# A change to a kernel

A Trainium2 kernel in Tile for eight cores. Each change is traced through the code before it is run; then its result is given, and at the end why.

## The inputs

From the reference program:

~~~python
D_MODEL = 1024
BATCH = 1
SEQ = 256
DEPTH = 2
N_MIXERS = 2
CONV_WIDTH = 31
SSM_GROUP = 16
SSM_GROUPS = D_MODEL // SSM_GROUP
SSM_STATE = 64
DT_MIN = 1e-3
DT_MAX = 1e-1
D_FF_DENSE = 2816
N_EXPERTS = 8
TOP_K = 2
D_FF_EXPERT = 3584
NORM_EPS = 1e-6
N_CONV_LAYERS = (DEPTH + 1) // 2
N_SSM_LAYERS = DEPTH // 2
kernel_name = "hybrid_conformer_s5_moe_adaln"
F32 = jnp.float32
~~~

The reference program's inputs, by name, type and shape, before any split over the cores:

~~~text
x: bfloat16 [1, 256, 1024]
c: bfloat16 [1, 1024]
mod_w: bfloat16 [2, 1024, 6144]
mod_b: bfloat16 [2, 6144]
norm1_g: bfloat16 [2, 1024]
norm2_g: bfloat16 [2, 1024]
conv_w_pw1: bfloat16 [1, 1024, 2048]
conv_b_pw1: bfloat16 [1, 2048]
conv_w_dw: bfloat16 [1, 31, 1024]
conv_b_dw: bfloat16 [1, 1024]
conv_ln_g: bfloat16 [1, 1024]
conv_ln_b: bfloat16 [1, 1024]
conv_w_pw2: bfloat16 [1, 1024, 1024]
conv_b_pw2: bfloat16 [1, 1024]
ssm_a_re: bfloat16 [1, 64, 64]
ssm_a_im: bfloat16 [1, 64, 64]
ssm_log_dt: bfloat16 [1, 64]
ssm_b_re: bfloat16 [1, 64, 64, 16]
ssm_b_im: bfloat16 [1, 64, 64, 16]
ssm_c_re: bfloat16 [1, 64, 16, 64]
ssm_c_im: bfloat16 [1, 64, 16, 64]
ssm_d: bfloat16 [1, 1024]
ssm_w_glu: bfloat16 [1, 1024, 2048]
ssm_b_glu: bfloat16 [1, 2048]
ffn_w_gate: bfloat16 [1, 1024, 2816]
ffn_w_up: bfloat16 [1, 1024, 2816]
ffn_w_down: bfloat16 [1, 2816, 1024]
moe_w_router: bfloat16 [1, 1024, 8]
moe_b_router: bfloat16 [1, 8]
moe_w_gate: bfloat16 [1, 8, 1024, 3584]
moe_w_up: bfloat16 [1, 8, 1024, 3584]
moe_w_down: bfloat16 [1, 8, 3584, 1024]
final_norm_g: bfloat16 [1024]
~~~

## The kernel

This version passes the check below. Parts that the changes do not touch are left out, as marked.

~~~python
import math
import numpy as np
import ml_dtypes
from concourse import bass, mybir
ALL = ("core_a", "core_b", "hbm")
BF = mybir.dt.bfloat16
F32 = mybir.dt.float32
A = mybir.AluOpType
AF = mybir.ActivationFunctionType
AX = mybir.AxisListType
RG = [list(range(8))]
EPS = 1e-6
CH = 64
def input_shard_spec():
    return {
        "c": (None, ALL),
        "mod_w": (None, ALL, None),
        "conv_w_pw2": (None, None, ALL),
        "conv_w_dw": (None, None, ALL),
        "conv_b_dw": (None, ALL),
        "ffn_w_gate": (None, None, ALL),
        "ffn_w_up": (None, None, ALL),
# ... lines 23 to 55 left out
def kernel(tc, ins, outs):
    nc = tc.nc
    V, S, G, T = nc.vector, nc.scalar, nc.gpsimd, nc.tensor
# ... lines 59 to 63 left out
    with tc.sbuf_pool(name="keep", bufs=1) as keep, \
# ... lines 65 to 67 left out
        def bank(shape, dt=F32, name="pb"):
            return ps.tile(shape, dt, name=name, tag="b", bufs=4)
        def quad(shape, dt=F32, name="pq"):
            return ps.tile(shape, dt, name=name, tag="q", bufs=1)
# ... lines 72 to 74 left out
        ch = chain_cm.__enter__()
        def nodep(a, b):
            tc.declare_no_dep(a.ins, b.ins.name, reason="disjoint banks and columns")
        def kt(shape, dt, name):
            return keep.tile(shape, dt, name=name)
        def ct(shape, dt, name, tag=None):
            return ch.tile(shape, dt, name=name, tag=tag or name)
        def cb(shape, dt, name, tag=None):
            return chb.tile(shape, dt, name=name, tag=tag or name)
# ... lines 84 to 100 left out
        def ld(t, src):
            return nc.sync.dma_start(out=t, in_=src)
# ... lines 103 to 117 left out
        K = kt([128, 644], BF, "K")
# ... lines 119 to 121 left out
        VB = ct([112, 128], BF, "VB")
# ... lines 123 to 139 left out
        def ldt(t, src):
            d = nc.sync.dma_start(out=t, in_=src)
            cost, i = 0, len(recent)
            while i and cost < depth[0]:
                i -= 1
                cost += recent[i][1]
            if i:
                tc.add_manual_dep(d.ins, recent[i - 1][0].ins.name, mybir.DependencyInfo(
                    mybir.DependencyClass.Sync, mybir.DependencyReason.DATA), reason="bulk throttle")
            recent.append((d, 33 + math.prod(t.shape) * 2 / 360))
# ... lines 150 to 156 left out
        FB = ((0, 4), (4, 4), (8, 4), (12, 2))
        def load_gu(pool, e, q, which=(0, 1)):
            f0, fn = FB[q]
            for a in which:
                t = pool.tile([128, 8, 128 * fn], BF, name=f"w{a}{e}{q}")
                (gw, uw)[a][e, q] = t
                st = (16 if e else 4) // fn
                for k in range(0, 8, st):
                    ldt(t[:, k:k + st, :], (mgr, mur)[a][e][:, k:k + st, 128 * f0:128 * (f0 + fn)])
        def load_dn(pool, e, q):
            f0, fn = FB[q]
            dw_[e, q] = pool.tile([128, fn, 1024], BF, name=f"dn{e}{q}")
            for f in range(0, fn, 1 + e):
                if e:
                    ldt(dw_[e, q][:, f:f + 2, :], mdr[e][:, f0 + f:f0 + f + 2, :])
                else:
                    for h in range(2):
                        ldt(dw_[e, q][:, f, 512 * h:512 * h + 512], mdr[e][:, f0 + f, 512 * h:512 * h + 512])
# ... lines 175 to 191 left out
        def warm(n):
            for _ in range(n):
                T.matmul(pq[:, 3, 128:512].rearrange("p (a b) -> p a b", a=3), lhsT=zz[:],
                         rhs=zz[:].unsqueeze(1).to_broadcast([128, 3, 128]), start=True, stop=True, skip_group_check=True)
        KT = cb([128, 8, 128], BF, "KT")
# ... lines 197 to 201 left out
        def table(fn):
            S.activation(wrm[0:1, 1:2], wrm[0:1, 0:1], fn)
# ... lines 204 to 207 left out
        MG = ct([128, 9, 4], F32, "MG")
        dec = cb([128, 2, 4, 32], F32, "dec")
        AP_ = ct([128, 2, 9, 4], F32, "AP_")
        PHs = cb([128, 2, 4, 32], F32, "PHs")
        ang = ct([128, 4, 41, 4], F32, "ang")
        CT = ct([128, 3, 128], BF, "CT")
        ABm = ct([128, 2, 8, 128], BF, "ABm")
        bb = ct([128, 2, 4, 16], F32, "bb")
        WO = cb([128, 2, 8, 128], BF, "WO")
        WS = cb([128, 2, 8, 128], BF, "WS")
        MAGIC = 12582912.0
        TP = 2 * math.pi
        def reduce_angle(x, k):
            V.tensor_scalar(k, x, 1.0 / TP, MAGIC, A.mult, A.add)
            V.tensor_scalar(k, k, MAGIC, None, A.subtract)
            V.scalar_tensor_tensor(x, k, -TP, x, A.mult, A.add)
        def prep0a():
            sdt4 = ct([4, 128], BF, "sdt4")
            G.tensor_copy(sdt4[:].rearrange("i (g p) -> i g p", g=2), sdt[:].unsqueeze(2).to_broadcast([4, 2, 64]))
            pt = bank([128, 16], BF)
            T.transpose(pt[:, 0:8], sa[:], ident[0:8, 0:8])
            T.transpose(pt[:, 8:12], sdt4[:], ident[0:4, 0:4])
            prep0t.append(pt)
        prep0t = []
        def prep0b():
            S.activation(dt_, ldtT, AF.Exp)
            V.tensor_tensor(t0, dt_, lre, A.mult)
            V.tensor_tensor(MG[:], mult[:, 0:9].unsqueeze(2).to_broadcast([128, 9, 4]),
                            t0.unsqueeze(1).to_broadcast([128, 9, 4]), A.mult)
            S.activation(MG[:], MG[:], AF.Exp)
        def prep1a():
            V.tensor_tensor(th_, dt_, lim, A.mult)
            reduce_angle(th_, thk)
            V.tensor_tensor(ang[:, 0], mult.unsqueeze(2).to_broadcast([128, 41, 4]),
                            th_.unsqueeze(1).to_broadcast([128, 41, 4]), A.mult)
            reduce_angle(ang[:, 0], ang[:, 1])
            V.tensor_scalar(ang[:, 0], ang[:, 0], 3.1415925, -3.1415925, A.min, A.max)
            V.scalar_tensor_tensor(ang[:, 1], ang[:, 0], -1.0, ang[:, 0], A.mult, A.max)
            V.tensor_scalar(ang[:, 1], ang[:, 1], -1.0, math.pi / 2, A.mult, A.add)
        def prep1b():
            S.activation(ang[:, 2:4], ang[:, 0:2], AF.Sin)
            for part in range(2):
                V.tensor_tensor(AP_[:, part], MG[:], ang[:, 3 - part, 0:9, :], A.mult)
        def prep1c():
            for part in range(2):
                V.tensor_copy(PHs[:, part], ang[:, 3 - part, 9:41, :].rearrange("p j i -> p i j"))
            V.tensor_copy(dec[:], MG[:, 8, :].unsqueeze(1).unsqueeze(3).to_broadcast([128, 2, 4, 32]))
            V.memset(dec[:, :, :, 0:1], 0.0)
        ff = ct([128, 8, 4], F32, "ff")
        def prep2a():
            den, rden, t1, t2 = (ff[:, i, :] for i in (0, 1, 5, 6))
            V.tensor_tensor(t1, lre, lre, A.mult)
            V.tensor_tensor(t2, lim, lim, A.mult)
            V.tensor_tensor(den, t1, t2, A.add)
            V.reciprocal(rden, den)
# ... lines 263 to 298 left out
        def prep3a():
            for part in range(2):
                for g in range(2):
                    G.tensor_scalar(cm[:, part, g, :], sC[:, part, :], msk[:, g:g + 1], None, A.mult)
        def prep3c():
            pc = bank([128, 2, 128], BF)
            for part in range(2):
                T.transpose(pc[:, part, :], cm[:, part].rearrange("p g q -> p (g q)"), ident)
            V.tensor_copy(CT[:, 0:2, :], pc[:])
            V.tensor_scalar(CT[:, 2, :], pc[:, 1, :], -1.0, None, A.mult)
# ... lines 309 to 322 left out
        def prep5(part, steps=(0, 1, 2)):
            for h in range(2):
# ... lines 325 to 331 left out
                else:
                    S.activation(WS[:, part, 4 * h:4 * h + 4, :], pw_[:], AF.Copy)
            if part == 0 or 2 not in steps:
                return
            pk = bank([128, 8, 32])
            for i in range(4):
                sl = slice(32 * i, 32 * i + 32)
                for m in range(8):
                    T.matmul(pk[sl, m, :], lhsT=ABm[:, 0, m, sl], rhs=CT[:, 0, sl], start=True, stop=False,
                             tile_position=(0, 32 * i))
                    T.matmul(pk[sl, m, :], lhsT=ABm[:, 1, m, sl], rhs=CT[:, 2, sl], start=False, stop=True,
                             tile_position=(0, 32 * i))
            for i in range(4):
                sl = slice(32 * i, 32 * i + 32)
                S.activation(KT[sl, :, sl], pk[sl, :, :], AF.Copy)
        with tc.collective(replica_groups=RG, shared_outs=[d[:] for d in dsts], sems=21) as cc:
            nsem = [0]
            def send(dst, src, pat, rearr=False):
                sem = cc.sems[nsem[0]]
                nsem[0] += 1
                kw = {"rearrange": pat} if rearr else {"repeat": pat}
                inc = cc.remote_dma_broadcast_einops(dst[:], src, remote_sem=sem, **kw)
                return sem, inc, dst
            def recv(h):
                cc.wait_inc(h[0], h[1], acquire=[h[2][:]])
            AGP = "R p f -> S p R f"
# ... lines 358 to 370 left out
            def modmm(w, n, name):
                pm = bank([128, n, 2])
                for j in range(n):
                    firstmm.append(T.matmul(pm[:, j, :], lhsT=w[:, 128 * j:128 * j + 128], rhs=hl[:], start=True, stop=True))
                r = ct([128, n], F32, name)
                V.tensor_reduce(r[:], pm[:], AX.X, A.add)
                return r
            def modsum(dst, o, n, base, name):
                t = ct([128, n], F32, name)
                V.tensor_reduce(t[:], dst[:].rearrange("p r f -> p f r"), AX.X, A.add)
                V.tensor_tensor(M[:, base:base + n], t[:], vb[:, base:base + n], A.add)
            def rbias():
                prb = bank([128, 8])
                T.matmul(prb[:], lhsT=ones[0:1, :], rhs=br[:], start=True, stop=False)
                for q in range(2):
                    for k in range(8):
                        T.matmul(prb[:], lhsT=sh4[:, k, q:q + 1].to_broadcast([128, 128]), rhs=wr[:, k, :], start=False, stop=q == 1 and k == 7)
                V.tensor_copy(rb[:], prb[:])
            rb = kt([128, 8], F32, "rb")
            s5w = cb([128, 6, 256], F32, "s5w")
            M = kt([128, 96], F32, "M")
# ... lines 392 to 401 left out
            tc.add_manual_dep(w1_dma[0].ins, firstmm[0].ins.name, mybir.DependencyInfo(
# ... lines 403 to 410 left out
            def rsq(src, name, pool=ch, scale=1.0 / 1024, between=None):
                r = pool.tile([128, 2, 2], F32, name=name)
                S.activation(r[:, 0, :], src, AF.Sqrt, bias=eps[:, 0:1], scale=scale)
                if between:
                    between()
                V.reciprocal(r[:, 1, :], r[:, 0, :])
                return r[:, 1, :]
# ... lines 418 to 425 left out
            def taps(eng, ks):
                for k in ks:
                    if eng is S:
                        S.activation(dg[:, k, :], ident, AF.Copy, scale=dw[:, k:k + 1])
                    else:
                        eng.tensor_scalar(dg[:, k, :], ident, dw[:, k:k + 1], None, A.mult)
            xn = ct([128, 2, 1024], BF, "xn")
            def small_copies():
                table(AF.Tanh)
                V.tensor_scalar(dw[:], pd[:, 0:31], 0.5, None, A.mult)
                V.tensor_copy(vb[:], pvb[:])
# ... lines 437 to 497 left out
            ia = S.activation(th[:], pa[1], AF.Tanh, bias=hvo[:, 0:1], scale=0.5)
            nodep(V.tensor_scalar(aa[:], pa[0], vo[:, 4:5], None, A.add), ia)
            V.scalar_tensor_tensor(up[:, 30:286], th[:], 1.0, aa[:], A.add, A.mult)
            taps(S, (18, 19, 20, 21))
# ... lines 502 to 507 left out
            def modrest(js):
                for j in js:
                    w, o = (modB, 128 * j) if j < 32 else (modC[(j - 32) // 16], 128 * ((j - 32) % 16))
                    T.matmul(pm2[:, j, :], lhsT=w[:, o:o + 128], rhs=hl[:], start=True, stop=True)
# ... lines 512 to 549 left out
            MO = kt([128, 12], F32, "MO")
            motmp = ct([128, 14, 8], F32, "motmp", tag="vtmp")
            def own(lo, n):
                V.tensor_tensor(motmp[:, lo:lo + n, :], M[:, 8 * lo:8 * lo + 8 * n].rearrange("p (a d) -> p a d", d=8),
                                oh.unsqueeze(1).to_broadcast([128, n, 8]), A.mult)
                V.tensor_reduce(MO[:, lo:lo + n], motmp[:, lo:lo + n, :], AX.X, A.add)
# ... lines 556 to 594 left out
            def hilo(src, name):
                t = ct([128, 8, 2], BF, name)
                V.tensor_copy(t[:, :, 0], src)
                V.tensor_tensor(t[:, :, 1], src, t[:, :, 0], A.subtract)
                return t
# ... lines 600 to 607 left out
            for b in range(2):
                sl = slice(128 * b, 128 * b + 128)
                recv(h_e2[b])
                for k in range(8):
                    T.matmul(pp2[b][:], lhsT=w2[:, k, :], rhs=e2d[b][:, k, :], start=k == 0, stop=k == 7)
                V.scalar_tensor_tensor(h1[:, sl], pp2[b][:], MO[:, 2:3], h0b[:, sl], A.mult, A.add)
                V.tensor_scalar(hs2[:, sl], h1[:, sl], so[:, 0:1], None, A.mult)
                h_e3.append(send(e3d[b], hs2[:, sl], AGP))
            warm(6)
            sh4 = hilo(M[:, 72:80], "sh4hl")
            def stats(h, name, pool=ch):
                sq = pool.tile([128, 256], BF, name="sq" + name)
                S.activation(sq[:], h[:], AF.Square)
                p = bank([128, 2])
                for b in range(2):
                    T.matmul(p[:, b:b + 1], lhsT=sq[:, 128 * b:128 * b + 128], rhs=ones[:, 0:1], start=True, stop=True)
                st = pool.tile([128, 2], F32, name="st" + name)
                V.tensor_copy(st[:], p[:])
                return st
            def statsum(d, name, pool=ch):
                r = pool.tile([128, 2], F32, name="ssum" + name)
                V.tensor_reduce(r[:], d.rearrange("p r f -> p f r"), AX.X, A.add)
                return rsq(r[:], "rs" + name, pool)
            def bcast(rs):
                pb = bank([128, 256])
                for b in range(2):
                    T.transpose(pb[:, 128 * b:128 * b + 128], rs[:, b:b + 1].to_broadcast([128, 128]), idf[:])
                return pb
            st3 = stats(h1, "3")
            table(AF.Sqrt)
            h_s3 = send(s3d, st3[:], AGP)
            prep3c()
            prep1c()
            fb = ct([128, 3, 2], F32, "fb")
            pfb = bank([128, 3, 2, 2])
            FT = ((0, 128), (128, 128), (256, 96))
            for fi_, (f0, fn) in enumerate(FT):
                for a, w in ((0, wg), (1, wu)):
                    for k in range(8):
                        T.matmul(pfb[0:fn, fi_, a, :], lhsT=w[:, k, f0:f0 + fn], rhs=sh2[:, k, :],
                                 start=k == 0, stop=k == 7)
                    warm(1)
            V.tensor_reduce(fb[:, 0:2, :], pfb[:, 0:2], AX.X, A.add)
            V.tensor_reduce(fb[0:96, 2, :], pfb[0:96, 2], AX.X, A.add)
            prep4(0, G, 0)
            warm(1)
            act = ct([128, 3, 256], BF, "act")
            gta = ct([128, 2, 2, 256], F32, "gta", tag="w1")
            gtb = ct([128, 4, 256], F32, "gtb", tag="xn")
            sga = ct([128, 2, 256], F32, "sga", tag="junk")
            gt = [gta[:, 0], gta[:, 1], gtb[:, 0:2]]
            sg = [sga[:, 0], sga[:, 1], gtb[:, 2]]
            rb3 = ct([128, 256], F32, "rb3", tag="h0b")
            pgs = []
            def gate_up(fi_):
                f0, fn = FT[fi_]
                pg = bank([128, 2, 256])
                for b in range(2):
                    if fi_ == 0:
                        recv(h_e3[b])
                    for a, w in ((0, wg), (1, wu)):
                        for k in range(8):
                            T.matmul(pg[0:fn, a, 128 * b:128 * b + 128], lhsT=w[:, k, f0:f0 + fn], rhs=e3d[b][:, k, :],
                                     start=k == 0, stop=k == 7)
                pgs.append(pg)
            lastdn = {}
            def down(fi_):
                f0, fn = FT[fi_]
                for d in range(8):
                    lastdn[d] = T.matmul(pq[:, d // 2, 256 * (d % 2):256 * (d % 2) + 256],
                                         lhsT=wd[0:fn, fi_, 128 * d:128 * d + 128], rhs=act[0:fn, fi_, :],
                                         start=fi_ == 0 and d % 2 == 0, stop=fi_ == 2, skip_group_check=True)
            gate_up(0)
            recv(h_s3)
            rs3 = statsum(s3d[:], "3")
            table(AF.Silu)
            prep3(0, (0, 1, 2))
            rb3p = bcast(rs3)
            V.tensor_copy(rb3[:], rb3p[:])
            gate_up(1)
            gate_up(2)
            for fi_, (f0, fn) in enumerate(FT):
                V.tensor_tensor(gt[fi_][0:fn], pgs[fi_][0:fn], rb3[0:fn].unsqueeze(1).to_broadcast([fn, 2, 256]), A.mult)
                S.activation(sg[fi_][0:fn], gt[fi_][0:fn, 0, :], AF.Silu, bias=fb[0:fn, fi_, 0:1])
                if fi_ == 0:
                    prep3(0, (3,))
                if fi_:
                    f0, fn = FT[fi_ - 1]
                    V.scalar_tensor_tensor(act[0:fn, fi_ - 1, :], gt[fi_ - 1][0:fn, 1, :], fb[0:fn, fi_ - 1, 1:2],
                                           sg[fi_ - 1][0:fn], A.add, A.mult)
                    down(fi_ - 1)
            V.scalar_tensor_tensor(act[0:96, 2, :], gt[2][0:96, 1, :], fb[0:96, 2, 1:2], sg[2][0:96], A.add, A.mult)
            down(2)
            prep4(0, G, 1)
            prep4(0, G, 2)
            a4s = ct([128, 2, 8, 128], BF, "a4s", tag="yT")
            ev4, h_a4 = {}, []
            for b in range(2):
                for q in range(4):
                    o = a4s[:, b, 2 * q:2 * q + 2, :]
                    i_ = pq[:, q, :].rearrange("p (a t) -> p a t", a=2)[:, :, 128 * b:128 * b + 128]
                    ev = S.activation(o, i_, AF.Copy) if q % 2 else V.tensor_copy(o, i_)
                    for (b_, q_), x in ev4.items():
                        if (q + q_) % 2:
                            nodep(ev, x)
                    for d in range(2 * q + 2, 8):
                        nodep(ev, lastdn[d])
                    ev4[b, q] = ev
                h_a4.append(send(a4d[b], a4s[:, b], "R p S f -> S p R f", rearr=True))
            prep4(1, G)
            prep3(1)
            prep5(0)
            warm(4)
            rbias()
            h2 = kt([128, 256], F32, "h2")
            sq5 = cb([128, 256], BF, "sq5")
            ph2 = [bank([128, 128]) for _ in range(2)]
            pst5 = bank([128, 2])
            for b in range(2):
                sl = slice(128 * b, 128 * b + 128)
                recv(h_a4[b])
                for r in range(8):
                    T.matmul(ph2[b][:], lhsT=ident, rhs=a4d[b][:, r, :], start=r == 0, stop=r == 7)
                V.scalar_tensor_tensor(h2[:, sl], ph2[b][:], MO[:, 5:6], h1[:, sl], A.mult, A.add)
                S.activation(sq5[:, sl], h2[:, sl], AF.Square)
                T.matmul(pst5[:, b:b + 1], lhsT=sq5[:, sl], rhs=ones[:, 0:1], start=True, stop=True)
            st5 = cb([128, 2], F32, "st5")
            V.tensor_copy(st5[:], pst5[:])
            table(AF.Sqrt)
            h_s5 = send(s5d, st5[:], AGP)
            prep5(1, (0,))
            warm(2)
            recv(h_s5)
            rs5 = statsum(s5d[:], "5", chb)
            prep5(1, (1, 2))
            table(AF.Gelu_apprx_tanh)
            rb5 = bcast(rs5)
            chain_cm.__exit__(None, None, None)
            late_cm = tc.sbuf_pool(name="late", bufs=1, reuse_waits="tile")
            late = late_cm.__enter__()
            for q in range(4):
                load_dn(late, 0, q)
            depth[0] = 5000
            for q in range(4):
                load_gu(late, 1, q, (0, 1) if q < 3 else (0,))
            u3 = s5w[:, 1, :]
            u = cb([128, 256], BF, "u")
            V.scalar_tensor_tensor(u3, rb5[:], so[:, 1:2], h2[:], A.mult, A.mult)
            V.tensor_scalar(u[:], u3, MO[:, 6:7], None, A.add)
            uv = u[:].rearrange("p (j l) -> p j l", l=8)
            pS = pq
            for part in range(2):
                for l in range(8):
                    for i in range(4):
                        sl = slice(32 * i, 32 * i + 32)
                        T.matmul(pS[:, i, 32 * part:32 * part + 32], lhsT=WS[sl, part, 7 - l, :], rhs=uv[sl, :, l],
                                 start=l == 0, stop=l == 7, tile_position=(32 * i, 0))
            py = bank([128, 256])
            pyv = py[:].rearrange("p (j l) -> p j l", l=8)
            T.matmul(pyv, lhsT=dd[:], rhs=uv, start=True, stop=False)
            for m in range(8):
                T.matmul(pyv[:, :, m:8], lhsT=KT[:, m, :], rhs=uv[:, :, 0:8 - m], start=False, stop=False)
            pd5 = bank([128, 384])
            def warm5(n):
                for _ in range(n):
                    T.matmul(pd5[:].rearrange("p (a b) -> p a b", a=3), lhsT=zz[:],
                             rhs=zz[:].unsqueeze(1).to_broadcast([128, 3, 128]), start=True, stop=True,
                             skip_group_check=True)
            warm5(6)
            Sv = pS[:, :, 0:64].rearrange("p i (m j) -> p m i j", m=2)
            rot = s5w[:, 2:4, :].rearrange("p a b -> p (a b)").rearrange("p (m i j) -> p m i j", m=4, i=4)
            sc = s5w[:, 4, :].rearrange("p (m i j) -> p m i j", m=2, i=4)
            g5 = s5w[:, 5, :].rearrange("p (m i j) -> p m i j", m=2, i=4)
            for q in range(2):
                V.tensor_tensor(rot[:, 2 * q:2 * q + 2], Sv, PHs[:, q].unsqueeze(1).to_broadcast([128, 2, 4, 32]), A.mult)
            V.tensor_tensor(sc[:, 0], rot[:, 0], rot[:, 3], A.add)
            V.tensor_tensor(sc[:, 1], rot[:, 1], rot[:, 2], A.subtract)
            V.tensor_tensor_scan(g5.rearrange("p m i j -> p (m i j)"), dec[:].rearrange("p m i j -> p (m i j)"),
                                 sc.rearrange("p m i j -> p (m i j)"), 0.0, A.mult, A.add)
            H = cb([128, 2, 4, 32], BF, "H")
            for q in range(2):
                V.tensor_tensor(rot[:, 2 * q:2 * q + 2], g5, PHs[:, q].unsqueeze(1).to_broadcast([128, 2, 4, 32]), A.mult)
            V.tensor_tensor(H[:, 0], rot[:, 0], rot[:, 3], A.subtract)
            V.tensor_tensor(H[:, 1], rot[:, 1], rot[:, 2], A.add)
            for part in range(2):
                for l in range(8):
                    for i in range(4):
                        sl = slice(32 * i, 32 * i + 32)
                        T.matmul(pyv[sl, 1:32, l], lhsT=WO[:, part, l, sl], rhs=H[:, part, i, 0:31],
                                 start=False, stop=part == 1 and l == 7, tile_position=(0, 32 * i))
            yg = cb([128, 256], BF, "yg")
            h_e6 = []
            for b in range(2):
                sl = slice(128 * b, 128 * b + 128)
                S.activation(yg[:, sl], py[:, sl], AF.Gelu_apprx_tanh)
                h_e6.append(send(e6d[b], yg[:, sl], AGP))
            pg2 = bank([128, 4, 2, 64])
            g2b = cb([128, 4, 2, 64], F32, "g2b", tag="s5w")
            G.tensor_copy(g2b[:].rearrange("p k a c -> p a k c"), M[:, 88:96].rearrange("p (a k) -> p a k", a=2)
                          .unsqueeze(3).to_broadcast([128, 2, 4, 64]))
            for kk in range(4):
                T.transpose(pg2[:, kk].rearrange("p a c -> p (a c)"),
                            g2b[:, kk].rearrange("p a c -> p (a c)"), idf[:])
            g2r = kt([128, 512], F32, "g2r")
            V.tensor_copy(g2r[:], pg2[:].rearrange("p k a c -> p (k a c)"))
            pfg = bank([128, 128])
            T.transpose(pfg[:], vo[:, 13:14].to_broadcast([128, 128]), idf[:])
            fgr = kt([128, 128], F32, "fgr")
            S.activation(fgr[:], pfg[:], AF.Copy)
            wrs = kt([128, 8], F32, "wrs")
            V.tensor_scalar(wrs[:], wro[:], so[:, 2:3], None, A.mult)
            warm5(5)
            h3 = kt([128, 256], F32, "h3")
            hsh = cb([128, 256], BF, "hsh")
            sq7 = cb([128, 256], BF, "sq7")
            seen = []
            for b in range(2):
                sl = slice(128 * b, 128 * b + 128)
                recv(h_e6[b])
                pz = [pq[:, 2 * a + b, 0:128] for a in range(2)]
                for a in (1, 0):
                    for k in range(8):
                        mm = T.matmul(pz[a], lhsT=wl[:, k, a, :], rhs=e6d[b][:, k, :], start=k == 0, stop=k == 7)
                        for x in seen:
                            nodep(mm, x)
                it = S.activation(th[:, sl], pz[1], AF.Tanh, bias=hvo[:, 1:2], scale=0.5)
                V.tensor_scalar(th[:, sl], th[:, sl], 1.0, so[:, 3:4], A.add, A.mult)
                iv = V.scalar_tensor_tensor(aa[:, sl], pz[0], vo[:, 11:12], th[:, sl], A.add, A.mult)
                seen += [it, iv]
                V.tensor_tensor(h3[:, sl], aa[:, sl], h2[:, sl], A.add)
                S.activation(sq7[:, sl], h3[:, sl], AF.Square)
                V.tensor_scalar(hsh[:, sl], h3[:, sl], so[:, 2:3], None, A.mult)
            table(AF.Sqrt)
            pl = bank([128, 2, 9])
            for b in range(2):
                T.matmul(pl[:, b, 0:8], lhsT=h3[:, 128 * b:128 * b + 128], rhs=wrs[:], start=True, stop=True)
            for b in range(2):
                T.matmul(pl[:, b, 8:9], lhsT=sq7[:, 128 * b:128 * b + 128], rhs=ones[:, 0:1], start=True, stop=True)
            st7 = kt([128, 18], F32, "st7")
            V.tensor_copy(st7[:], pl[:].rearrange("p b e -> p (b e)"))
            h_s7 = send(s7d, st7[:], AGP)
            ptm = bank([128, 2, 128], BF)
            for b in range(2):
                T.transpose(ptm[:, b, :], hsh[:, 128 * b:128 * b + 128], ident)
            htm = kt([128, 2, 128], BF, "htm")
            V.tensor_copy(htm[:], ptm[:])
            h_e7 = send(e7d, htm[:], "R p b f -> S p R b f")
            ph3 = bank([128, 2, 128])
            for b in range(2):
                T.transpose(ph3[:, b, :], h3[:, 128 * b:128 * b + 128], idf[:])
            h3t = kt([128, 2, 128], F32, "h3t")
            warm(6)
            for q in range(4):
                T.matmul(pq[:, q, :].rearrange("p (a b) -> p a b", a=4), lhsT=zz[:],
                         rhs=zz[:].unsqueeze(1).to_broadcast([128, 4, 128]), start=True, stop=True, skip_group_check=True)
            warm5(8)
            recv(h_s7)
            lsum = kt([128, 2, 9], F32, "lsum")
            V.tensor_reduce(lsum[:].rearrange("p b e -> p (b e)"), s7d[:].rearrange("p r f -> p f r"), AX.X, A.add)
            rs7 = rsq(lsum[:, :, 8], "rs7", keep)
            table(AF.Silu)
            S.activation(h3t[:], ph3[:], AF.Copy)
            lg = kt([128, 2, 8], F32, "lg")
            mx = kt([128, 2, 8], F32, "mx")
            ix = kt([128, 2, 8], mybir.dt.uint32, "ix")
            eq = kt([128, 2, 2, 2], F32, "eq")
            ge = kt([128, 2, 2, 2], F32, "ge")
            for b in range(2):
                V.scalar_tensor_tensor(lg[:, b, :], lsum[:, b, 0:8], rs7[:, b:b + 1], rb[:], A.mult, A.add)
            for b in range(2):
                V.max(mx[:, b, :], lg[:, b, :])
            for b in range(2):
                V.max_index(ix[:, b, :], mx[:, b, :], lg[:, b, :])
            V.tensor_tensor(eq[:], ix[:, :, 0:2].unsqueeze(2).to_broadcast([128, 2, 2, 2]),
                            eid.unsqueeze(1).to_broadcast([128, 2, 2, 2]), A.is_equal)
            sel = kt([128, 2, 2], BF, "sel")
            V.tensor_tensor(sel[:], eq[:, :, :, 0], eq[:, :, :, 1], A.add)
            ppos = bank([128, 3, 2])
            T.matmul(ppos[:, 0, :], lhsT=tri, rhs=sel[:, 0, :], start=True, stop=True)
            T.matmul(ppos[:, 1, :], lhsT=tri, rhs=sel[:, 1, :], start=True, stop=False)
            T.matmul(ppos[:, 1, :], lhsT=ones, rhs=sel[:, 0, :], start=False, stop=True)
            T.matmul(ppos[:, 2, :], lhsT=ones, rhs=c31[:], start=True, stop=False)
            T.matmul(ppos[:, 2, :], lhsT=ones, rhs=sel[:, 0, :], start=False, stop=False)
            T.matmul(ppos[:, 2, :], lhsT=ones, rhs=sel[:, 1, :], start=False, stop=True)
            warm5(5)
            recv(h_e7)
            S.activation(hn[:, 0], e7d[:, :, 0, :], AF.Copy, scale=rs7[:, 0:1])
            V.tensor_scalar(hn[:, 1], e7d[:, :, 1, :], rs7[:, 1:2], None, A.mult)
            cb_cm.__exit__(None, None, None)
            lateB_cm = tc.sbuf_pool(name="lateB", bufs=1, side="right", reuse_waits="tile")
            lateB = lateB_cm.__enter__()
            depth[0] = 5000
            load_gu(lateB, 1, 3, (1,))
            for q in range(4):
                load_dn(lateB, 1, q)
            P = kt([128, 2, CH], BF, "P")
            XT = kt([128, 8, CH], BF, "XT")
            posn = kt([128, 2], F32, "posn")
            left = kt([128, 2], F32, "left")
            Pg = kt([128, 2, 2, CH], BF, "Pg")
            hT = kt([128, 14, CH], BF, "hT")
            PT = kt([128, 256], BF, "PT")
            Y = kt([128, 512], BF, "Y")
            sg_ = [kt([128, 2, CH], BF, f"sgm{i}") for i in range(2)]
            gate = kt([128, 2, 2], F32, "gate")
            gk = kt([128, 2, 2], F32, "gk")
            ms = kt([128, 2], F32, "ms")
            nch = kt([1, 2], mybir.dt.int32, "nch")
            cntf = kt([1, 2], F32, "cntf")
            B_ = [bank([128, 512], name=f"B{i}") for i in range(3)]
            Bt = bank([128, 256], BF, name="Bt")
            io = iota[:, 0:CH]
            def gather():
                pgt = B_[2][:].rearrange("p (k c) -> p k c", k=8)
                for k in range(8):
                    for b in range(2):
                        T.matmul(pgt[:, k, :], lhsT=hn[:, b, k, :], rhs=P[:, b, :], start=b == 0, stop=b == 1)
                for h in range(2):
                    V.tensor_tensor(XT[:, 4 * h:4 * h + 4, :], pgt[:, 4 * h:4 * h + 4, :],
                                    M[:, 72 + 4 * h:76 + 4 * h].unsqueeze(2).to_broadcast([128, 4, CH]), A.add)
            def chunk(e):
                for b in range(2):
                    V.tensor_scalar(Pg[:, b], io.unsqueeze(1).to_broadcast([128, 2, CH]), pos[:, b, e:e + 1],
                                    gate[:, b, e:e + 1], A.is_equal, A.mult)
                V.tensor_scalar(pos[:, :, e], pos[:, :, e], -float(CH), None, A.add)
                for f2 in range(7):
                    pe = B_[f2 % 2][:, 0:256].rearrange("p (a f c) -> p a f c", a=2, f=2)
                    for ff_ in range(2):
                        f = 2 * f2 + ff_
                        q, fl_ = f // 4, 128 * (f % 4)
                        for a, w in ((0, gw), (1, uw)):
                            for k in range(8):
                                T.matmul(pe[:, a, ff_, :], lhsT=w[e, q][:, k, fl_:fl_ + 128],
                                         rhs=XT[:, k, :], start=k == 0, stop=k == 7)
                    sgm = sg_[f2 % 2]
                    S.activation(sgm[:], pe[:, 0], AF.Silu)
                    V.tensor_tensor(hT[:, 2 * f2:2 * f2 + 2, :], pe[:, 1], sgm[:], A.mult)
                    if f2 == 1:
                        for b in range(2):
                            T.transpose(Bt[:, 128 * b:128 * b + 128], Pg[:, b].rearrange("p a c -> p (a c)"), ident)
                        V.tensor_copy(PT[:], Bt[:])
                    if f2 == 2:
                        if e == 0:
                            V.tensor_scalar(left[:, 0:1], left[:, 0:1], -float(CH), None, A.add)
                            V.tensor_scalar(left[:, 1:2], left[:, 0:1], 32.0, None, A.is_gt)
                            V.tensor_tensor(posn[:], pos[:, :, 0], pos[:, :, 1], A.subtract)
                            V.scalar_tensor_tensor(posn[:], posn[:], left[:, 1:2], pos[:, :, 1], A.mult, A.add)
                        for b in range(2):
                            V.tensor_scalar(P[:, b, :], io, posn[:, b:b + 1] if e == 0 else pos[:, b, 1:2], None, A.is_equal)
                pY = [B_[1 - c][:, 0:256] for c in range(2)]
                order = [(c, f) for c in range(2) for f in range(6)] + [(c, f) for f in range(6, 12) for c in range(2)]
                for c, f in order + [(c, f) for c in range(2) for f in (12, 13)]:
                    for h in range(2):
                        T.matmul(pY[c][64 * h:64 * h + 64, :], lhsT=hT[:, f, :],
                                 rhs=dw_[e, f // 4][:, f % 4, 512 * h + 256 * c:512 * h + 256 * c + 256],
                                 start=f == 0, stop=f == 13, tile_position=(0, 64 * h))
                for c in range(2):
                    V.tensor_tensor(Y[:, 256 * c:256 * c + 256], pY[c], g2r[:, 256 * c:256 * c + 256], A.mult)
                gather()
                for c in range(2):
                    for b in range(2):
                        for h in range(2):
                            T.matmul(pq[:, 2 * h + b, 256 * c:256 * c + 256],
                                     lhsT=PT[64 * h:64 * h + 64, 128 * b:128 * b + 128],
                                     rhs=Y[64 * h:64 * h + 64, 256 * c:256 * c + 256], start=False, stop=True,
                                     tile_position=(64 * h, 0), skip_group_check=True)
            pos = kt([128, 2, 2], F32, "pos")
            V.scalar_tensor_tensor(pos[:], ppos[:, 0:2, :], 1.0, sel[:], A.add, A.mult)
            V.tensor_scalar(cntf[:], ppos[0:1, 2, :], 1.0 / 64, MAGIC, A.mult, A.add)
            V.tensor_scalar(P[:, 0, :], io, pos[:, 0, 0:1], None, A.is_equal)
            V.tensor_scalar(P[:, 1, :], io, pos[:, 1, 0:1], None, A.is_equal)
            V.tensor_scalar(nch[:], cntf[:], MAGIC, 1.0, A.subtract, A.max)
            V.tensor_tensor(ms[:], mx[:, :, 0], mx[:, :, 1], A.subtract)
            V.tensor_tensor(gk[:], ms[:].unsqueeze(2).to_broadcast([128, 2, 2]),
                            sgn.unsqueeze(1).to_broadcast([128, 2, 2]), A.mult)
            S.activation(gk[:], gk[:], AF.Tanh)
            V.tensor_copy(left[:, 0:1], ppos[:, 2, 0:1])
            V.tensor_scalar(gk[:], gk[:], 0.5, 0.5, A.mult, A.add)
            V.tensor_tensor(ge[:], eq[:], gk[:].unsqueeze(2).to_broadcast([128, 2, 2, 2]), A.mult)
            V.tensor_tensor(gate[:], ge[:, :, :, 0], ge[:, :, :, 1], A.add)
            gather()
            n = [nc.values_load(nch[0:1, e:e + 1], min_val=1, max_val=4) for e in range(2)]
            loops = []
            for e in range(2):
                kw = {"semaphores": loops[0].semaphores} if e else {}
                loops.append(tc.For_i(0, n[e], 1, iteration_sync="reg_based", keep_semaphores=True, **kw))
                with loops[e]:
                    chunk(e)
            ev, h_a8 = {}, []
            for b in range(2):
                for h in range(2):
                    o = hn[:, b, 4 * h:4 * h + 4, :]
                    i_ = pq[:, 2 * h + b, :].rearrange("p (r f) -> p r f", r=4)
                    ev[b, h] = S.activation(o, i_, AF.Copy) if h else V.tensor_copy(o, i_)
                    for o_ in ev:
                        if o_[1] != h:
                            nodep(ev[b, h], ev[o_])
                h_a8.append(send(a8d[b], hn[:, b], "R p S f -> S p R f", rearr=True))
            table(AF.Sqrt)
            p8 = [bank([128, 128]) for _ in range(2)]
            for b in range(2):
                T.matmul(p8[b][:], lhsT=idf[:], rhs=h3t[:, b], start=True, stop=False)
            warm(6)
            sq9 = kt([128, 2, 128], BF, "sq9")
            st9 = [kt([128, 1], F32, f"st9{b}") for b in range(2)]
            h_s9, h_e9 = [], []
            for b in range(2):
                recv(h_a8[b])
                for r in range(8):
                    T.matmul(p8[b][:], lhsT=ident, rhs=a8d[b][:, r], start=False, stop=r == 7)
                S.activation(sq9[:, b], p8[b][:], AF.Square, accum_out=st9[b][:])
                V.tensor_tensor(e9s[b][:], p8[b][:], fgr[:], A.mult)
                h_s9.append(send(s9d[b], st9[b][:], AGP))
                h_e9.append(send(e9d[b], e9s[b][:], AGP))
            ot = hn
            ss9 = [kt([128, 3], F32, f"ss9{b}") for b in range(2)]
            def rs9(b):
                recv(h_s9[b])
                V.tensor_reduce(ss9[b][:, 0:1], s9d[b][:].rearrange("p r f -> p f r"), AX.X, A.add)
                S.activation(ss9[b][:, 1:2], ss9[b][:, 0:1], AF.Sqrt, bias=eps[:, 0:1], scale=1.0 / 1024)
            rs9(0)
            for b in range(2):
                V.reciprocal(ss9[b][:, 2:3], ss9[b][:, 1:2])
                recv(h_e9[b])
                for h in range(2):
                    V.tensor_scalar(ot[:, b, 4 * h:4 * h + 4], e9d[b][:, 4 * h:4 * h + 4, :], ss9[b][:, 2:3], None, A.mult)
                    (S if h and b else nc.sync).dma_start(out=out[0, 128 * b:128 * b + 128, 512 * h:512 * h + 512],
                                                          in_=ot[:, b, 4 * h:4 * h + 4].rearrange("p r f -> p (r f)"))
                    if b == h == 0:
                        rs9(1)
            tc.clear_semaphores(loops[1].semaphores)
            late_cm.__exit__(None, None, None)
            lateB_cm.__exit__(None, None, None)
~~~

## The check

Each version is built for the chip and then run in the instruction-level simulator with its race detector on. The run must end, and the outputs must be finite and agree with the reference within bounds. A version can fail by a data race, a semaphore race, a deadlock, NaN or inf, wrong values, a read of memory that it has not written, or a refusal by the build. The simulator fills memory that was never written with NaN and refuses most reads of bytes that still belong to an earlier tile. Tile gives a tile its slot at its first write; tiles of one tag take their slots in the order in which the code first writes them, while other ready work may be reordered; a deadlock over slots is found when the kernel is built.

## Change 1, to the kernel above

~~~diff
--- before.py
+++ after.py
@@ -831,10 +831,14 @@
                         for x in seen:
                             nodep(mm, x)
                 it = S.activation(th[:, sl], pz[1], AF.Tanh, bias=hvo[:, 1:2], scale=0.5)
+                for x in seen:
+                    nodep(it, x)
                 V.tensor_scalar(th[:, sl], th[:, sl], 1.0, so[:, 3:4], A.add, A.mult)
                 iv = V.scalar_tensor_tensor(aa[:, sl], pz[0], vo[:, 11:12], th[:, sl], A.add, A.mult)
                 seen += [it, iv]
                 V.tensor_tensor(h3[:, sl], aa[:, sl], h2[:, sl], A.add)
+            for b in range(2):
+                sl = slice(128 * b, 128 * b + 128)
                 S.activation(sq7[:, sl], h3[:, sl], AF.Square)
                 V.tensor_scalar(hsh[:, sl], h3[:, sl], so[:, 2:3], None, A.mult)
             table(AF.Sqrt)
@@ -866,7 +870,6 @@
             V.tensor_reduce(lsum[:].rearrange("p b e -> p (b e)"), s7d[:].rearrange("p r f -> p f r"), AX.X, A.add)
             rs7 = rsq(lsum[:, :, 8], "rs7", keep)
             table(AF.Silu)
-            S.activation(h3t[:], ph3[:], AF.Copy)
             lg = kt([128, 2, 8], F32, "lg")
             mx = kt([128, 2, 8], F32, "mx")
             ix = kt([128, 2, 8], mybir.dt.uint32, "ix")
@@ -892,6 +895,7 @@
             warm5(5)
             recv(h_e7)
             S.activation(hn[:, 0], e7d[:, :, 0, :], AF.Copy, scale=rs7[:, 0:1])
+            S.activation(h3t[:], ph3[:], AF.Copy)
             V.tensor_scalar(hn[:, 1], e7d[:, :, 1, :], rs7[:, 1:2], None, A.mult)
             cb_cm.__exit__(None, None, None)
             lateB_cm = tc.sbuf_pool(name="lateB", bufs=1, side="right", reuse_waits="tile")
@@ -982,10 +986,10 @@
                             sgn.unsqueeze(1).to_broadcast([128, 2, 2]), A.mult)
             S.activation(gk[:], gk[:], AF.Tanh)
             V.tensor_copy(left[:, 0:1], ppos[:, 2, 0:1])
+            gather()
             V.tensor_scalar(gk[:], gk[:], 0.5, 0.5, A.mult, A.add)
             V.tensor_tensor(ge[:], eq[:], gk[:].unsqueeze(2).to_broadcast([128, 2, 2, 2]), A.mult)
             V.tensor_tensor(gate[:], ge[:, :, :, 0], ge[:, :, :, 1], A.add)
-            gather()
             n = [nc.values_load(nch[0:1, e:e + 1], min_val=1, max_val=4) for e in range(2)]
             loops = []
             for e in range(2):
~~~

### Trace

1. The hunks, in order.
 - Hunk 1a: after `it = S.activation(th[:, sl], pz[1], ...)` a loop declares `nodep(it, x)` for every x in `seen`. It touches PSUM tile `pq`, banks 2 and 3 for `pz[1]`, and the SBUF tiles `th`, `aa`.
 - Hunk 1b: the `sq7` and `hsh` writes move into a second loop over b.
 - Hunk 2: the `h3t` copy out of `ph3` leaves its place after `table(AF.Silu)`.
 - Hunk 3: that copy returns after the `hn[:, 0]` activation, before `cb_cm.__exit__`.
 - Hunk 4: `gather()` moves ahead of three small Vector ops on `gk`, `ge`, `gate`.

2. Banks for hunk 1a. `pq` is indexed `[:, q, :]` with 512 fp32 columns per q, so each q is one 2 KiB bank. `pz = [pq[:, 2 * a + b, 0:128] for a in range(2)]` gives b=0: pz[0] in bank 0, pz[1] in bank 2. For b=1: pz[0] in bank 1, pz[1] in bank 3.

3. First trip, b=0: `seen` is empty, so no declaration. Then `seen += [it, iv]`, with it0 reading bank 2 and iv0 reading bank 0.

4. Last trip, b=1: it1 reads bank 3 and writes `th[:, 128:256]`. `nodep(it1, it0)`: both on ScalarE; it0 reads bank 2 and writes `th[:, 0:128]`. `nodep(it1, iv0)`: iv0 reads bank 0, `th[:, 0:128]` and `vo`, and writes `aa[:, 0:128]`. Question: does any shared byte or bank join these pairs? Banks 3 against 2 and 0 differ; columns 128:256 against 0:128 are disjoint. The PSUM page of the Trainium skill says a collision needs the same bank and quadrant, so no conflict arises. The Vector rewrite of `th[:, 0:128]` is absent from `seen` and keeps its own tracking.

5. Does the declaration remove an ordering needed transitively? it1 needs the matmuls of b=1 on bank 3, and that edge is not declared away. Those matmuls wait on `recv(h_e6[1])` and already carry `nodep(mm, x)`. The later user of bank 0, `for q in range(4): T.matmul(pq[:, q, :]...)`, writes all banks and depends on it0, iv0, it1 and iv1 directly, since no declaration names those matmuls. The pair edges dropped were not the only guard of any byte.

6. Hunk 1b. `sq7[:, sl]` and `hsh[:, sl]` read `h3[:, sl]`, which both trips of the first loop write. `sl` is rebound inside the second loop, so b=0 covers 0:128 and b=1 covers 128:256. The readers, `pl` matmuls and `ptm` transposes, come after. `Square` before `table(AF.Sqrt)` keeps its place. Vector now runs the b=1 gate before the b=0 `hsh`; no value changes.

7. Hunks 2 and 3, pool slots. `bank` uses tag "b" with bufs=4. First writes near here, in order: pg2, pfg, pl, ptm, ph3, ppos, then B0, B1, B2, Bt. The tile `pd5` is held from before by warm5, whose last call is `warm5(5)` ahead of `recv(h_e7)`. Allocation in code order: py, pd5, pg2, pfg take four; pl needs a release, with py, pg2 and pfg all readable by then; ptm and ph3 likewise. After that pd5, pl, ptm, ph3 are held. ppos needs one of them: pl is released by `V.tensor_copy(st7[:], pl...)`, ptm by the `htm` copy. So ppos does not need ph3.

8. Does anything that must precede the moved copy wait for ph3's release? Between the two places the only new "b" tile is ppos. The moved copy's queue predecessors on ScalarE are `rs7`, `table(AF.Silu)` and `hn[:, 0]`, which waits for `recv(h_e7)`; that send needs htm, not h3t. B0, B1, B2 and Bt are first written after: they take four slots, from pd5, pl/ptm, ph3 and ppos. ppos is read by `pos`, `cntf` and `left`. B2 is the first of these written, in `gather()`; B0 and B1 follow in `chunk`, then Bt at f2 == 1. ph3's copy is emitted before all of them, so no cycle.

9. Is the ph3 read itself sound? `h3t` is a `keep` tile, and `ph3` is a PSUM tile, so the exit of `cb` does not touch them. ScalarE may read PSUM and writes fp32 to SBUF. `h3t` is first read by `T.matmul(p8[b][:], lhsT=idf[:], rhs=h3t[:, b], ...)`, after the loops. Copy needs no special table set, as the skill's ScalarE page puts copy in every set.

10. Hunk 4. `gather()` reads `hn`, `P`, `M` and writes B2 and `XT`. `P[:, 0, :]` and `P[:, 1, :]` are written above, before the moved call, and both `hn` halves earlier. `gk`, `ge`, `gate` are read first in `chunk`, through `gate[:, b, e:e + 1]`; all three are still written before the loops. `left` from ppos is copied before `gather()`, so ppos's last reader precedes B2's first write, and no slot wait inverts. Order on Vector changes: XT additions wait for matmuls, which wait only on P and hn, none on gk.

11. Weighing. No certain fault was found. The riskiest access is it1 reading bank 3 without edges to it0 and iv0, closed by `pz = [pq[:, 2 * a + b, 0:128] ...]` and `sl`. A residual risk is an unseen slot order. The forecast is a pass.

Verdict before the run: it passes the check (chance of passing: 90 in 100).

### Result

The version was refused by the build.

~~~text
ValueError: declare_no_dep: I-1512 -> I-1491 (reason: disjoint banks and columns) is not allowed: it is a manual_schedule() region's issue order on Activation
~~~

## Trying a fix

The build refuses a no-dependency declaration from I-1512 to I-1491, because that pair is a `manual_schedule()` region's issue order on Activation. Hunk 1a's `for x in seen: nodep(it, x)` brings it about. On trip b=0 `seen` is empty; it then becomes [it, iv]. On trip b=1 the first x is the earlier `it`. Both are `S.activation`, so I-1512 is the second trip's `it` and I-1491 the first's; `iv` runs on Vector and cannot be the named partner. Disjoint banks and columns do not matter, since the refused edge is queue order. This repair skips the ScalarE entries and keeps the declaration against `iv`. Narrowing this loop does that and leaves `seen` whole for `nodep(mm, x)`, whose matmuls share no engine with its entries. The printed `ev4` and `ev` loops pair different engines by parity.

~~~diff
--- before.py
+++ after.py
@@ -832,5 +832,5 @@
                             nodep(mm, x)
                 it = S.activation(th[:, sl], pz[1], AF.Tanh, bias=hvo[:, 1:2], scale=0.5)
-                for x in seen:
+                for x in seen[1::2]:
                     nodep(it, x)
                 V.tensor_scalar(th[:, sl], th[:, sl], 1.0, so[:, 3:4], A.add, A.mult)
~~~

`seen[1::2]` is empty at b=0 and holds only the first `iv` at b=1, so no Activation pair is declared. The remaining pair reads banks 3 and 0 and touches disjoint columns of `th`. Hidden risks are the later `ph3` copy and the earlier `gather()`: `ppos` can use the slot of `pl` or `ptm`, and `B2` is written after the copy, so four slots should suffice. A pass is likely. Chance of passing: 90 in 100.

The patched version passed the check.

The run confirms the cause and cures the fault: the same-engine declaration is gone and the one against the first trip's `iv` stays. The patched version was not run on a chip. It gives up only the waiver between the two Tanh instructions, whose order the ScalarE queue sets anyway. No other printed `nodep` needs mending. No run tested hunks 1b to 4 alone.

## Why change 1 failed

The message states the rule that decides the case: a `manual_schedule()` region sets an issue order on an engine, and the build refuses a `declare_no_dep` that names a pair which is that issue order. The rule concerns the queue, not memory, so disjoint bytes cannot satisfy it. Before the change `it` was named only in `nodep(mm, x)`, against matmuls on TensorE, and the issue order on ScalarE stood between the two trips untouched. The printed lines do not show where the region is opened; that both instructions lie in it comes from the message.

On a chip. The build refuses this version, so no program exists and nothing reaches a chip.

The trace in hindsight. Step 4 went wrong. It wrote "both on ScalarE" and then tested only bytes and banks. That the builder would accept a waiver between two instructions of one engine was assumed.

The rule itself comes from the message. The printed code pointed to it, though: every other printed `nodep` crosses engines. `mm` on TensorE is paired with `it` and `iv`, and the Vector instruction beside `ia` with `ia` on ScalarE. The a4s loop is guarded by `if (q + q_) % 2`, the final one by `if o_[1] != h`; both guards pick pairs of one ScalarE and one Vector instruction. The a4s loop's other `nodep` names matmuls in `lastdn`. Step 11 then called the access of it1 without edges to it0 and iv0 the riskiest and closed it by disjointness.

Step 7 has a slip too: it lists B0, B1, B2, Bt as the order of first writes, but `gather()` writes B2 first, then `chunk` writes B0, B1 and Bt, as step 8 says. Step 10 says that `gk`, `ge` and `gate` are read first in `chunk`; only `gate` is read there, while `gk` and `ge` are read before the loops. Neither changes the result. The moves in hunks 2 to 4 stand in the patched version, which passed, so the closings on them agree with its run.

To carry over. When a change adds a `declare_no_dep`, write down the engine of both instructions on each loop trip; in a manual_schedule() region the build refuses a pair that is the region's issue order on one engine, however disjoint their banks and columns are.
